# A change to a kernel

A Trainium2 kernel in raw Bass. Each change is traced through the code before it is run; then its result is given, and at the end why.

## The inputs

From the reference program:

~~~python
D_MODEL = 1024
BATCH = 1
SEQ = 512
DEPTH = 1
HEAD_DIM = 64
NORM_EPS = 1e-6
RWKV_HEADS = 8
RWKV_WIDTH = RWKV_HEADS * HEAD_DIM
LORA_DECAY = 64
LORA_AAA = 64
LORA_GATE = 128
RWKV_COLS = 3 * RWKV_WIDTH + LORA_DECAY + LORA_AAA + LORA_GATE
RWKV_SPLITS = (RWKV_WIDTH, 2 * RWKV_WIDTH, 3 * RWKV_WIDTH,
               3 * RWKV_WIDTH + LORA_DECAY, 3 * RWKV_WIDTH + LORA_DECAY + LORA_AAA)
RWKV_GN_EPS = 64e-5
CONV_WIDTH = 512
CONV_K = 3
CONV_COLS = 3 * CONV_WIDTH
ATTN_GROUPS = ((128, 1), (512, 4), (2048, 16))
HEADS_PER_GROUP = 4
ATTN_HEADS = HEADS_PER_GROUP * len(ATTN_GROUPS)
ATTN_WIDTH = ATTN_HEADS * HEAD_DIM
ATTN_COLS = 3 * ATTN_WIDTH
ATTN_OUT_WIDTH = HEADS_PER_GROUP * HEAD_DIM
ALIBI_MAX_EXP = 8.0
N_BRANCH = 3
GATE_COLS = N_BRANCH * D_MODEL
IN_COLS = RWKV_COLS + CONV_COLS + ATTN_COLS + GATE_COLS
IN_SPLITS = (RWKV_COLS, RWKV_COLS + CONV_COLS, RWKV_COLS + CONV_COLS + ATTN_COLS)
D_FF = ((8 * D_MODEL + 767) // 768) * 256
~~~

The reference program's inputs, by name, type and shape:

~~~text
x: float32 [1, 512, 1024]
norm_mix_pre: float32 [1, 1024]
norm_mix_post: float32 [1, 1024]
norm_ffn_pre: float32 [1, 1024]
norm_ffn_post: float32 [1, 1024]
w_in: float32 [1, 1024, 8704]
rwkv_mu: float32 [1, 1792]
rwkv_w0: float32 [1, 512]
rwkv_w_up: float32 [1, 64, 512]
rwkv_a0: float32 [1, 512]
rwkv_a_up: float32 [1, 64, 512]
rwkv_g_up: float32 [1, 128, 512]
rwkv_k_k: float32 [1, 512]
rwkv_k_a: float32 [1, 512]
rwkv_r_k: float32 [1, 8, 64]
rwkv_ln_w: float32 [1, 512]
rwkv_ln_b: float32 [1, 512]
conv_w: float32 [1, 3, 512]
w_branch: float32 [1, 1280, 1024]
w_out: float32 [1, 1024, 1024]
w_ffn_in: float32 [1, 1024, 5632]
w_ffn_out: float32 [1, 2816, 1024]
~~~

## The kernel

This version passes the check below. Parts that the changes do not touch are left out, as marked.

~~~python
import math
from contextlib import ExitStack
import concourse.bass as bass
from concourse import mybir
def hybrid_layer(nc, x, norm_mix_post, norm_ffn_pre, norm_ffn_post, w_in, rwkv_w_up, rwkv_a_up, rwkv_g_up,
                 rwkv_ln_w, rwkv_ln_b, w_branch, w_out, w_ffn_in, w_ffn_out, x_t, channel_params, out, spill):
    F = mybir.dt.float32
    R = mybir.dt.float32r
    I32 = mybir.dt.int32
    ALU = mybir.AluOpType
    ACT = mybir.ActivationFunctionType
    AX = mybir.AxisListType.X
    P = 128
    SEQ, D = x.shape[1], x.shape[2]
    NT = SEQ // P
    KT = D // P
# ... lines 17 to 50 left out
    N_MERGE, N_OUT, N_FIN, N_FOUT = D // SC, KT // 2, FT, FT // 2
    S_ATT = N_WIN + 1
    S_MERGE = [N_WIN] + [S_ATT + g for g in range(1, N_MERGE)]
    S_OUT = N_WIN + N_MERGE + 1
    S_FIN = S_OUT + N_OUT
    N_PLAIN = 6
    N_MIX = N_FIN - N_PLAIN
    S_FOUT = S_FIN + N_PLAIN
# ... lines 59 to 75 left out
    with ExitStack() as ctx:
# ... lines 77 to 79 left out
        def fixed(name, shape, dt=F):
# ... lines 81 to 87 left out
        a_hi = fixed("a_hi", [P, KT, SEQ], R)
        a_lo = fixed("a_lo", [P, KT, SEQ], R)
# ... lines 90 to 93 left out
        head_rows = nc.alloc_sbuf_tensor_at("head_rows", [P, 2 * P], F, offset=top[0])
# ... lines 95 to 105 left out
        def arena(name, shape, offset, dt=F):
# ... lines 107 to 197 left out
        N_FORMS = 7
        A11, S1, A12, S2, RS, S3, A22 = range(N_FORMS)
# ... lines 200 to 207 left out
        squares, row_at = arena("squares", [P, D], AT_FORM(S3))
# ... lines 209 to 216 left out
        a_norm, _ = arena("a_norm", [P, KT, SEQ], 4 * SEQ * 6)
        s_raw, _ = arena("s_raw", [P, 4, KT // 2, HALF], 4 * SEQ * 14)
        f_gate = nc.alloc_sbuf_tensor_at("f_gate", [P, SEQ], F, offset=AT_RUN)
        f_sig = nc.alloc_sbuf_tensor_at("f_sig", [P, SEQ], F, offset=AT_RUN + 4 * SEQ)
        def turned_over(name, shape, offset, dt=F):
# ... lines 222 to 230 left out
        t12_raw = nc.alloc_sbuf_tensor_at("t12_raw", [P, 2 * BLK], F, offset=AT_RUN)
# ... lines 232 to 236 left out
        ps = ctx.enter_context(nc.psum_tensor("ps", [P, 8, SEQ], F))
# ... lines 238 to 242 left out
        def sem(name):
            return ctx.enter_context(nc.semaphore(name))
# ... lines 245 to 255 left out
        win_loaded, dil_loaded, conv_loaded = sem("win_loaded"), sem("dil_loaded"), sem("conv_loaded")
# ... lines 257 to 269 left out
        turned, h_hi_ready, h_lo_ready = sem("turned"), sem("h_hi_ready"), sem("h_lo_ready")
# ... lines 271 to 281 left out
        kk_ready, sq_ready, ssq_done, ssq_ready = Signal("kk_ready"), Signal("sq_ready"), Signal("ssq_done"), Signal("ssq_ready")
        norm_ready, ops_ready, g_ready, rk_ready = Signal("norm_ready"), Signal("ops_ready"), Signal("g_ready"), Signal("rk_ready")
        toks_done, toks_ready, bonus_done = Signal("toks_done"), Signal("toks_ready"), Signal("bonus_done")
        mt_done, mt_ready = Signal("mt_done", NH // 2), Signal("mt_ready", NH // 2)
        pairs_ready, halves_ready = Signal("pairs_ready"), Signal("halves_ready")
        excess_done, excess_turned = Signal("excess_done", LEVELS - 1), Signal("excess_turned", LEVELS - 2)
        cross_done, cross_ready = Signal("cross_done"), Signal("cross_ready")
        w_done, w_ready = Signal("w_done"), Signal("w_ready")
        x_done, x_ready = Signal("x_done", 2), Signal("x_ready", 2)
        u_done, u_ready = Signal("u_done", 2), Signal("u_ready", 2)
        s_done, s_ready = Signal("s_done", 2), Signal("s_ready", 2)
        y_done = Signal("y_done", 2)
        y_mid, y_sq, y_var = Signal("y_mid"), Signal("y_sq"), Signal("y_var")
        y_std, y_ready, y_turned, y_a_ready = Signal("y_std"), Signal("y_ready"), Signal("y_turned"), Signal("y_a_ready")
        state_zero = sem("state_zero")
        y_hi_ready, y_lo_ready = sem("y_hi_ready"), sem("y_lo_ready")
        att_tile_done = sem("att_tile_done")
        att_merged, pair_merged, merged_ready = sem("att_merged"), sem("pair_merged"), sem("merged_ready")
        branch_read = sem("branch_read")
        z_tile_done, z_root, x1_ready = sem("z_tile_done"), sem("z_root"), sem("x1_ready")
        f_gate_ready, f_read = sem("f_gate_ready"), sem("f_read")
        silu_sig, f_act_ready, f_hi_ready, f_lo_ready = sem("silu_sig"), sem("f_act_ready"), sem("f_hi_ready"), sem("f_lo_ready")
        row_ready = sem("row_ready")
        class Later:
            def __init__(self, earlier, used):
# ... lines 307 to 314 stand in the diff
        lo_group_landed = [sem(f"form_lo_landed_{i}") for i in range(len(lo_groups))]
        group_of = lambda f: [f in group for group in lo_groups].index(True)
        a_normed = after_turns(xm_ready)
        s_made = after_turns(lora_ready)
        form_hi_ready = after_turns(gate_ready)
        form_neg_ready = after_turns(z_done)
        b_hi_made = after_turns(g_done)
        b_lo_made = after_turns(z_ready)
        t1_made = after_turns(sig_ready)
        t2_made = after_turns(sums_run)
        t3_made = after_turns(exps_ready)
        t4_made = after_turns(kk_ready)
        t12_hi_made = after_turns(sq_ready)
        t12_lo_made = after_turns(ssq_done)
        t4_hi_made = after_turns(ssq_ready)
        t4_lo_made = after_turns(norm_ready)
        late_hi_made = after_turns(ops_ready)
        late_neg_made = after_turns(g_ready)
        late_lo_first = after_turns(rk_ready)
        p1_done = after_turns(toks_done)
        q5_done = after_turns(toks_ready)
        c11_done = after_turns(bonus_done)
        u2_done = after_turns(pairs_ready)
        c12_done = after_turns(halves_ready)
        u3_done = after_turns(cross_done)
# ... lines 340 to 411 left out
        K1, K2 = slice(0, KT // 2), slice(KT // 2, KT)
        a_block = {A11: a_norm[:, K1, EARLY], A12: a_norm[:, K2, EARLY], A22: a_norm[:, K2, LATE]}
        s_block = {S1: s_raw[:, 0], S2: s_raw[:, 1], S3: s_raw[:, 2], RS: s_raw[:, 3]}
        form_raw = lambda f: a_block[f] if f in a_block else s_block[f]
        FORM_ORDER = [A11, A12, A22, S1, S2, S3, RS]
# ... lines 417 to 435 left out
            def link(self, ins):
                self.k += 1
                ins.then_inc(self.sem, 1)
                self.eng.wait_ge(self.sem, self.turn * self.per + self.base + self.k)
# ... lines 440 to 447 left out
        def _(sp):
# ... lines 449 to 465 left out
            for i, (k0, k1) in enumerate(PIECES):
# ... lines 467 to 484 left out
            sp.dma_start(cols(CONV_T, 3 * CJ), sd[:, SPILL_CONV:SPILL_CONV + 3 * CJ]).then_inc(conv_loaded, 16)
# ... lines 486 to 510 left out
            sp.wait_ge(pv_done, N_PAIRS)
            sp.wait_ge(spilled[1 - last], SPILLED[1 - last])
            sp.wait_ge(spilled[last], SPILLED[last] - 16)
            sp.dma_start(g_att[:, 0:KT // 2], gate[2][:, 0:KT // 2]).then_inc(g_att_loaded[0], 16)
            sp.wait_ge(spilled[last], SPILLED[last])
            sp.dma_start(g_att[:, KT // 2:KT], gate[2][:, KT // 2:KT]).then_inc(g_att_loaded[1], 16)
            load_merge(1)
            sp.wait_ge(y_lo_ready, BT)
            load_gates(0)
            load_gates(1)
            for g in range(2, N_MERGE):
                load_merge(g)
                sp.wait_ge(pair_merged, g - 1)
                load_gates(g)
            for m in range(N_OUT):
                par.b = (S_OUT + m) % 2
                load(S_OUT + m, [(half2(par.b), wo[m])])
                if m == 0:
                    sp.wait_ge(slot_used, S_ATT + 1)
                    sp.dma_start(x_in[:], x[0].rearrange("(t p) d -> p t d", p=P)).then_inc(xin_loaded, 16)
                    sp.dma_start(gain_mix[:], norm_mix_post.broadcast_to((P, D))).then_inc(gains_loaded, 16)
                if m == 1:
                    sp.wait_ge(slot_used, S_OUT)
                    sp.wait_ge(pair_merged, N_MERGE)
                    sp.dma_start(gain_pre[:], norm_ffn_pre.broadcast_to((P, D))).then_inc(gains_loaded, 16)
            wf2 = w_ffn_in[0].rearrange("(k p) (half n c) -> n half p k c", p=P, c=P, half=2)
# ... lines 537 to 545 stand in the diff
                sp.wait_ge(t4_made.sem, t4_made.base + s + 1)
                if s == 0:
                    sp.wait_ge(late_lo_first.sem, late_lo_first.base + 1)
                else:
                    sp.wait_ge(late_lo_landed[s % 2].sem, late_lo_landed[s % 2].base + 16 * ((s + 1) // 2))
            for s in range(N_MIX):
                if s < 2:
                    sp.wait_ge(lo_ready, lo_of(S_FOUT + s - 2))
                else:
                    mix_raw_free(s - 2)
                dst = w_raw[:, mix_buf(s)].rearrange("p (half k c) -> p half k c", k=KT, half=2)
                for half in range(2):
                    sp.dma_start(dst[:, half], wf2[N_PLAIN + s, half]).then_inc(mix_loaded[s % 2].sem, 16)
            for m in range(N_FOUT):
                par.b = (S_FOUT + m) % 2
                if m < 2:
                    mix_raw_free(N_MIX - 2 + m)
                load(S_FOUT + m, [(half2(par.b), wd[m])])
                if m == 1:
                    sp.wait_ge(c21_done.sem, c21_done.base + N_MIX)
                    sp.dma_start(gain_ffn[:], norm_ffn_post.broadcast_to((P, D))).then_inc(gain_ffn_loaded, 16)
            sp.wait_ge(out_stored, 16 * NT)
        def raw_value(n, i=None, stride=2):
            extra = sum(1 for m in range(S_FIN, min(n + 1, S_FOUT)) if m % 2 == n % 2)
            value = 16 * (n // 2 + n % 2 + extra)
            if i is None:
                return value
            return i * (stride // 2 * (32 if n >= S_FIN else 16)) + value
        @block.gpsimd
        def _(pool):
# ... lines 576 to 578 left out
            def low(n, b):
                pool.wait_ge(hi_ready, n + 1)
                for q in range(LO_PARTS):
                    c = slice(q * SLOT // LO_PARTS, (q + 1) * SLOT // LO_PARTS)
                    g.tensor_tensor(w_lo[:, b, c], w_raw[:, b, c], w_hi[:, b, c].bitcast(F), ALU.subtract).then_inc(lo_ready, 1)
            for i, (k0, k1) in enumerate(PIECES):
# ... lines 585 to 589 left out
                g.tensor_tensor(w_lo[:, 0, c], w_raw[:, 0, c], w_hi[:, 0, c].bitcast(F),
# ... lines 591 to 612 left out
            low(2, 0)
# ... lines 614 to 619 left out
            low(3, 1)
            for lv in range(LEVELS):
                if lv == LEVELS // 2:
                    low(4, 0)
# ... lines 624 to 638 left out
            low(5, 1)
            with pool.Fori(3, S_REST // 2 + 1, 1) as i:
                for b in range(2):
                    low(i * 2 + b, b)
# ... lines 643 to 649 left out
                                     pattern=[[1, 2 * P]], channel_multiplier=-HD))
                last = g.affine_select(out=rows, in_=rows, compare_op=ALU.is_ge, fill=0.0, base=HD - 1,
                                       pattern=[[-1, 2 * P]], channel_multiplier=HD)
                if kind < NK - 1:
                    link(last)
            last.then_inc(dist_ready, 1)
            pool.wait_ge(dist_ready, 3)
            with pool.Fori(S_REST // 2 + 1, (S_FIN + 1) // 2, 1) as i:
                for b in range(2):
                    low(i * 2 + b, b)
            def form_low(f):
                pool.wait_ge(form_neg_ready.sem, form_neg_ready.base + FORM_ORDER.index(f) + 1)
                pool.dma_start(form_lo[f][:], form_raw(f), accum_op=ALU.add).then_inc(lo_group_landed[group_of(f)], 16)
            def b_low(s):
                b = mix_buf(s)
                pool.wait_ge(b_hi_made.sem, b_hi_made.base + s + 1)
                g.tensor_tensor(w_lo[:, b, 0:2 * BLK], w_raw[:, b, 0:2 * BLK], w_hi[:, b, 0:2 * BLK].bitcast(F),
                                ALU.subtract).then_inc(b_lo_made.sem, 1)
            def t12_low(s):
                b = mix_buf(s)
                pool.wait_ge(t12_hi_made.sem, t12_hi_made.base + s + 1)
                g.tensor_tensor(w_lo[:, b, 2 * BLK:], t12_of(s)[:], w_hi[:, b, 2 * BLK:].bitcast(F),
                                ALU.subtract).then_inc(t12_lo_made.sem, 1)
            def late_low(s):
                pool.wait_ge(late_neg_made.sem, late_neg_made.base + s)
# ... lines 675 to 695 stand in the diff
            t12_low(1)
            late_low(1)
            for n in range(N_MIX - 2):
                b_low(n + 2)
                t12_low(n + 2)
                late_low(n + 2)
            low(S_FOUT, S_FOUT % 2)
            with pool.Fori((S_FOUT + 1) // 2, N_SLOTS // 2, 1) as i:
                for b in range(2):
                    low(i * 2 + b, b)
        @block.scalar
        def _(act):
            s = nc.scalar
            ch = Chain(act, act_chain)
            link = ch.link
            def high(n, loaded, b):
                act.wait_ge(raw_loaded[b], loaded)
                if not (isinstance(n, int) and n < 2):
                    act.wait_ge(slot_used, n - 1)
                s.copy(w_hi[:, b], w_raw[:, b]).then_inc(hi_ready, 1)
            def root_mean_square(src, junk, c, root, squared, n, done):
                s.activation(junk, src, ACT.Square, accum_out=stat[:, c:c + 1]).then_inc(squared, 1)
                act.wait_ge(squared, n)
                s.activation(stat[:, root:root + 1], stat[:, c:c + 1], ACT.Sqrt, bias=stat[:, S_EPS:S_EPS + 1],
                             scale=1.0 / D).then_inc(done, 1)
# ... lines 721 to 729 left out
            def high_turned(t):
                for half in range(2):
                    act.wait_ge(turned, 2 * t + half + 1)
                    s.copy(a_hi[:, 4 * half:4 * half + 4, t * P:(t + 1) * P], turned_half(t, half)).then_inc(h_hi_ready, 1)
# ... lines 734 to 736 left out
            for i, (k0, k1) in enumerate(PIECES):
# ... lines 738 to 754 left out
            for i in range(NT):
# ... lines 756 to 758 left out
                s.copy(a_hi[:, 2 * i:2 * i + 2], x_ct[:, 2 * i:2 * i + 2]).then_inc(a_hi_ready, 1)
# ... lines 760 to 951 left out
            for g in range(N_MERGE):
# ... lines 953 to 956 left out
                s.copy(a_hi[:, 2 * g:2 * g + 2], merged[:, 2 * g:2 * g + 2]).then_inc(merged_ready, 1)
# ... lines 958 to 961 left out
            z_root_of(0, 0, S_FIN)
            z_root_of(1, 0, S_FIN)
            high_turned(0)
            high(S_FIN, raw_value(S_FIN), S_FIN % 2)
            high_turned(1)
            z_root_of(2, 0, S_FIN)
            z_root_of(3, 0, S_FIN)
            high_turned(2)
            high(S_FIN + 1, raw_value(S_FIN + 1), (S_FIN + 1) % 2)
# ... lines 971 to 976 left out
            def plain_high(n):
                high(S_FIN + n, raw_value(S_FIN + n), (S_FIN + n) % 2)
            def form_high(f):
                if f in a_block:
                    act.wait_ge(a_normed.sem, a_normed.base + (2 if f == A11 else 4))
                else:
                    act.wait_ge(s_made.sem, s_made.base + (S1, S2, S3, RS).index(f) + 1)
                s.copy(form_hi[f][:], form_raw(f)).then_inc(form_hi_ready.sem, 1)
                s.activation(form_lo[f][:], form_raw(f), ACT.Copy, scale=-1.0).then_inc(form_neg_ready.sem, 1)
# ... lines 986 to 1010 left out
            def t4_high(m):
                act.wait_ge(t4_made.sem, t4_made.base + m + 1)
                if m < 2:
                    act.wait_ge(slot_used, S_FOUT)
                else:
                    act.wait_ge(c21_done.sem, c21_done.base + m - 1)
                s.copy(late_hi[:, m % 2, 2 * BLK:], t4_of(m)).then_inc(t4_hi_made.sem, 1)
# ... lines 1018 to 1026 left out
                if m < 2:
                    act.wait_ge(slot_used, S_FOUT)
                else:
                    act.wait_ge(up2_made.sem, up2_made.base + m - 1)
                s.copy(q5_sb[:, m % 2], y_ps(m)).then_inc(q5_kept.sem, 1)
            def sigmoid_1(m):
                act.wait_ge(c11_done.sem, c11_done.base + m + 1)
                if m > 0:
                    act.wait_ge(f1_made.sem, f1_made.base + m)
                s.activation(gate_1[:], c11_ps(m), ACT.Sigmoid).then_inc(sig1_ready.sem, 1)
            def sigmoid_2(m):
                act.wait_ge(c21_done.sem, c21_done.base + m + 1)
                if m > 0:
                    act.wait_ge(f_act_ready, N_PLAIN + m)
                s.activation(gate_2[:], x_ps(m), ACT.Sigmoid).then_inc(sig2_ready.sem, 1)
            def f_high(m):
                act.wait_ge(f_act_ready, 2 * m + 2)
                if m >= 2:
                    act.wait_ge(slot_used, S_FOUT + m - 1)
                else:
                    freed = (p1_done, q5_done)[m]
                    act.wait_ge(freed.sem, freed.base + N_MIX)
                s.copy(f_hi[m % 2][:], f_all[:, 2 * m:2 * m + 2]).then_inc(f_hi_ready, 1)
            def first_out_high(m):
                act.wait_ge(u2_done.sem, u2_done.base + N_MIX - 1 + m)
# ... lines 1052 to 1070 stand in the diff
            b_high(1)
            plain_sigmoid(5)
            keep_p1(0)
            late_high(0)
# ... lines 1075 to 1082 stand in the diff
                if n == 0:
                    keep_p1(1)
                if n + 2 < N_MIX:
                    b_high(n + 2)
                if 0 < n < N_MIX - 1:
                    keep_p1(n + 1)
                if n + 2 < N_MIX:
                    t12_high(n + 2)
                else:
                    first_out_high(n + 2 - N_MIX)
                if n > 0:
                    sigmoid_2(n - 1)
                if n + 1 < N_MIX:
                    t4_high(n + 1)
                    keep_q5(n + 1)
                if n + 2 < N_MIX:
                    late_high(n + 2)
                else:
                    f_high(n + 2 - N_MIX)
            sigmoid_2(N_MIX - 1)
            for m in range(2, N_FOUT):
                high(S_FOUT + m, raw_value(S_FOUT + m), (S_FOUT + m) % 2)
                f_high(m)
            for t in range(NT + 1):
                if t < NT:
# ... lines 1108 to 1112 left out
        def _(dve):
# ... lines 1114 to 1116 left out
            def add_normed(t, xin, gain, dst, done):
# ... lines 1118 to 1121 left out
                v.tensor_tensor(dst[:, t], xin[:, t], row[:], ALU.add).then_inc(done, 1)
# ... lines 1123 to 1125 left out
            link(v.tensor_scalar(params[:, C_OMKA:C_OMKA + NJ], params[:, C_KA:C_KA + NJ], -1.0, 1.0, ALU.mult, ALU.add))
            pre = [params[:, C_PRE + k:C_PRE + k + 1] for k in range(KT)]
            for k in range(KT):
                dve.wait_ge(b_hi_ready, k + 1)
                v.scalar_tensor_tensor(out=b_lo[:, k], in0=x_ct[:, k], scalar=pre[k], in1=b_hi[:, k].bitcast(F),
                                       op0=ALU.mult, op1=ALU.subtract).then_inc(b_lo_ready, 1)
                for i, (k0, k1) in enumerate(PIECES):
                    if k == k1 - 1:
# ... lines 1134 to 1139 left out
                        v.tensor_tensor(w_lo[:, 1, c], w_raw[:, 1, c], w_hi[:, 1, c].bitcast(F),
                                        ALU.subtract).then_inc(second_lo_ready if k1 < KT else lo_ready, 1 if k1 < KT else LO_PARTS)
            link(v.memset(proj[:, 0:RT, 0:PAD], 0.0))
            for k in range(1, KT):
# ... lines 1144 to 1146 left out
                v.tensor_tensor(sq_sum[:], sq_sum[:], sq_x[:, k % 2], ALU.add).then_inc(sq_added, 1)
# ... lines 1148 to 1155 left out
            def low_part(i):
                dve.wait_ge(a_hi_ready, i + 1)
                k = slice(2 * i, 2 * i + 2)
                v.tensor_tensor(a_lo[:, k], x_ct[:, k], a_hi[:, k].bitcast(F), ALU.subtract).then_inc(a_lo_ready, 1)
            MIXED_AFTER = {N_RWKV - 3: (0, 2 * NJ), N_RWKV - 2: (2 * NJ, 3 * NJ), N_RWKV - 1: (3 * NJ, RT)}
            def mix_tokens(T, j0, j1):
# ... lines 1162 to 1177 left out
                for dst, (before, now) in parts:
                    last = v.tensor_tensor(dst, dst, now, ALU.add)
                return last
            slope = [2.0 ** (-8.0 * (a + 1) / (HG * NG)) for a in range(HG * NG)]
            def window_bias():
# ... lines 1183 to 1187 left out
                for hh in range(HG):
                    last = v.scalar_tensor_tensor(out=bias_win[:, hh], in0=dist_f[:], scalar=-slope[hh],
                                                  in1=mask_f[:], op0=ALU.mult, op1=ALU.add)
                link(last)
            def dilated_bias():
# ... lines 1193 to 1199 left out
                for gi in range(1, NG):
                    mask = ahead_f if DILATION[gi] == STRIDE else skip_f
                    for hh in range(HG):
                        last = v.scalar_tensor_tensor(out=bias_dil[:, hh, (gi - 1) * P:gi * P], in0=step_f[:],
                                                      scalar=-STRIDE * slope[gi * HG + hh], in1=mask[:],
                                                      op0=ALU.mult, op1=ALU.add)
# ... lines 1206 to 1237 left out
            def later_tap(k):
                for t in range(CJ):
                    last = v.scalar_tensor_tensor(out=cols(X0 + t)[:, 0], in0=proj[:, C0 + t, k:k + SEQ], scalar=tap(k, t),
                                                  in1=cols(X0 + t)[:, 0], op0=ALU.mult, op1=ALU.add)
                last.then_inc(conv_step, 1)
            def first_taps():
                dve.wait_ge(conv_loaded, 16)
# ... lines 1245 to 1260 left out
            def rwkv(T):
# ... lines 1262 to 1273 left out
                v.tensor_tensor(sig[:, :, low_j], z[:, :, low_j], base[:, :, low_j].broadcast_to((P, 2, NJ // 2, P)), ALU.add)
                for b in range(2):
                    last = v.tensor_tensor(sig[:, :, high_j, own[b]], z[:, :, high_j, other[b]],
                                           base[:, :, high_j].broadcast_to((P, 2, NJ // 2, HD)), ALU.add)
# ... lines 1278 to 1282 left out
                link(v.tensor_tensor_scan(cum[:].rearrange("p j t -> p (j t)"), chunk_run[:],
                                          sig[:, 0].rearrange("p j t -> p (j t)"), 0.0, ALU.mult, ALU.add))
                v.tensor_tensor(prev[:], cum[:], sig[:, 0], ALU.subtract).then_inc(sums_run.sem, 1)
                link(v.tensor_tensor(k2[:], sig[:, 1], par(C_KA), ALU.mult))
                link(v.tensor_tensor(k2[:], k2[:], par(C_OMKA), ALU.add))
# ... lines 1288 to 1309 left out
                for i, pair in enumerate(MT_PAIRS):
# ... lines 1311 to 1328 left out
                v.tensor_tensor(first(0), first(0), qb[:].rearrange("p h (n b) -> p (h n) b", b=1),
                                ALU.add).then_inc(pairs_ready.sem, 1)
# ... lines 1331 to 1338 left out
                for lv in range(1, LEVELS - 1):
# ... lines 1340 to 1344 left out
                    if lv == LEVELS - 2:
                        need(excess_turned, lv - 1)
                        link(v.tensor_tensor(tt[:], tt[:], ident_pair[:].unsqueeze(1).broadcast_to((P, NH, HD)), ALU.add))
                    need(excess_done, lv)
                    for a, hs, to, landed in LANDED:
                        dst = first_half[lv](tt[to, hs]).rearrange("p h n b -> p (h n) b")
                        last = v.tensor_tensor(dst, dst, ps[landed, a, 0:P].rearrange("p (m b) -> p m b", b=1 << lv),
                                               ALU.add)
# ... lines 1353 to 1368 left out
                for c in range(2):
                    need(s_done, c)
                    for h in range(2):
                        last = v.tensor_tensor(state[own[h], :, h], state[own[h], :, h],
                                               ps[own[h], 1, 0:NJ * HD].rearrange("p (j v) -> p j v", j=NJ), ALU.add)
# ... lines 1374 to 1382 left out
                for c in range(2):
                    last = v.tensor_reduce(by_pair(small[own[c], 40:40 + NH]), y_ps[c], AX, ALU.add)
# ... lines 1385 to 1391 left out
                link(v.tensor_reduce(small[:, 48:48 + NH], y2[:], AX, ALU.add))
                v.tensor_scalar(small[:, 48:48 + NH], small[:, 48:48 + NH], 1.0 / HD, GN_EPS, ALU.mult, ALU.add).then_inc(y_var.sem, 1)
# ... lines 1394 to 1402 left out
                link(v.tensor_tensor(y1[:], y1[:], lnw[1], ALU.add))
                link(v.tensor_tensor(y1[:], y1[:], y2[:], ALU.add))
# ... lines 1405 to 1419 left out
            def softmax_input(p):
                kind = p // 2
                dve.wait_ge(scores_done, p + 1)
                for u in (2 * p, 2 * p + 1):
# ... lines 1424 to 1428 left out
                    if kind == 0:
                        v.scalar_tensor_tensor(out=pb[:, 0, P:2 * P], in0=sc[:, 0, P:2 * P], scalar=HD ** -0.5,
                                               in1=bias_win[:, hh, P:2 * P], op0=ALU.mult, op1=ALU.add)
                    t0 = 1 - kind
                    last = v.scalar_tensor_tensor(out=pb[:, t0:NT], in0=sc[:, t0:NT], scalar=HD ** -0.5,
                                                  in1=(bias_win, bias_dil)[kind][:, hh].unsqueeze(1).broadcast_to((P, NT - t0, 2 * P)),
                                                  op0=ALU.mult, op1=ALU.add)
# ... lines 1436 to 1446 left out
            def low_parts(t0, t1):
                for t in range(t0, t1):
                    dve.wait_ge(y_hi_ready, t + 1)
                    v.tensor_tensor(y_lo(t), y_part(t), y_hi(t).bitcast(F), ALU.subtract).then_inc(y_lo_ready, 1)
# ... lines 1451 to 1475 left out
            link(v.tensor_tensor(den[row4, 0], den[row4, 0], den[row4, 1], ALU.add))
# ... lines 1477 to 1479 left out
            for j in range(2):
# ... lines 1481 to 1484 left out
                v.tensor_tensor(y_c[:, j], y_c[:, j], term, ALU.add).then_inc(y_c_ready, 1)
# ... lines 1486 to 1495 left out
            for g in range(N_MERGE):
# ... lines 1497 to 1499 left out
                for br in range(2):
# ... lines 1501 to 1503 left out
                    last = v.tensor_tensor(pair, pair, tmp[:], ALU.add)
# ... lines 1505 to 1508 left out
                v.tensor_tensor(a_lo[:, 2 * g:2 * g + 2], pair, a_hi[:, 2 * g:2 * g + 2].bitcast(F), ALU.subtract).then_inc(a_lo_ready, 1)
# ... lines 1510 to 1522 left out
            def widened(t):
                dve.wait_ge(z_root, t + 1)
                for half in range(2):
                    c = slice(half * SEQ, (half + 1) * SEQ)
                    v.scalar_tensor_tensor(out=x1_wide[:, t, c], in0=x_gained[:, t, c], scalar=sigma(t), in1=z_gained[:, t % 2, c],
                                           op0=ALU.mult, op1=ALU.add).then_inc(wide_ready, 1)
            def low_turned(t):
                for half in range(2):
                    dve.wait_ge(h_hi_ready, 2 * t + half + 1)
                    c = slice(t * P, (t + 1) * P)
                    k = slice(4 * half, 4 * half + 4)
                    v.tensor_tensor(a_lo[:, k, c], turned_half(t, half), a_hi[:, k, c].bitcast(F), ALU.subtract).then_inc(h_lo_ready, 1)
            def z_to_x1(t):
                link(v.tensor_tensor(x1[:, t], z_of(t), gain_mix[:], ALU.mult))
            def x1_of(t):
                link(v.reciprocal(z_rstd(t), sigma(t)))
                v.scalar_tensor_tensor(out=x1[:, t], in0=x1[:, t], scalar=z_rstd(t), in1=x_in[:, t],
                                       op0=ALU.mult, op1=ALU.add).then_inc(x1_ready, 1)
            z_with_gains(0)
            z_to_x1(0)
            widened(0)
            x1_of(0)
            z_with_gains(1)
            z_to_x1(1)
            widened(1)
            low_turned(0)
            low_turned(1)
            z_with_gains(2)
            widened(2)
            z_with_gains(3)
            widened(3)
            low_turned(2)
            low_turned(3)
            x1_of(1)
            z_to_x1(2)
            x1_of(2)
            z_to_x1(3)
            x1_of(3)
            for t in range(NT):
                dve.wait_ge(x1_root, t + 1)
# ... lines 1563 to 1568 stand in the diff
                bank = (S_FIN + n) % 2 * 2
                dve.wait_ge(slot_used, n + S_FIN + 1)
                v.tensor_tensor(f_gate[:], ps[:, bank], row_scale[:], ALU.mult).then_inc(f_gate_ready, 1)
                v.tensor_tensor(f_all[:, n], ps[:, bank + 1], row_scale[:], ALU.mult).then_inc(f_read, 1)
                dve.wait_ge(f_read, n + 1)
                link(v.tensor_tensor(f_all[:, n], f_all[:, n], f_gate[:], ALU.mult))
                dve.wait_ge(silu_sig, n + 1)
# ... lines 1576 to 1583 stand in the diff
            def mixed_forms():
                dve.wait_ge(a_normed.sem, a_normed.base + 4)
                late_1, late_2 = a_norm[:, K1, LATE], a_norm[:, K2, LATE]
                v.tensor_tensor(s_block[S1], late_1, late_2, ALU.subtract).then_inc(s_made.sem, 1)
                dve.wait_ge(s_made.sem, s_made.base + 1)
                v.tensor_tensor(s_block[S2], s_block[S1], a_block[A11], ALU.subtract).then_inc(s_made.sem, 1)
                v.tensor_tensor(s_block[S3], a_block[A11], late_1, ALU.subtract).then_inc(s_made.sem, 1)
                dve.wait_ge(s_made.sem, s_made.base + 2)
                v.tensor_tensor(s_block[RS], s_block[S2], a_block[A12], ALU.add).then_inc(s_made.sem, 1)
            def raw_block(s, i):
# ... lines 1594 to 1600 stand in the diff
                v.tensor_tensor(t[:, 0:BLK], raw_block(s, 0), raw_block(s, 2), ALU.add).then_inc(t1_made.sem, 1)
                dve.wait_ge(t1_made.sem, t1_made.base + s + 1)
                v.tensor_tensor(t[:, BLK:], t[:, 0:BLK], raw_block(s, 3), ALU.add).then_inc(t2_made.sem, 1)
            def t3(s):
# ... lines 1605 to 1611 stand in the diff
                dve.wait_ge(t4_hi_made.sem, t4_hi_made.base + s + 1)
                v.tensor_tensor(late_lo[:, s % 2, 2 * BLK:], t4_of(s), late_hi[:, s % 2, 2 * BLK:].bitcast(F),
                                ALU.subtract).then_inc(t4_lo_made.sem, 1)
            def first_late_low():
                dve.wait_ge(late_hi_made.sem, late_hi_made.base + 1)
                v.tensor_tensor(late_lo[:, 0, 0:2 * BLK], w_raw[:, mix_buf(0), 2 * BLK:], late_hi[:, 0, 0:2 * BLK].bitcast(F),
                                ALU.subtract).then_inc(late_lo_first.sem, 1)
            def gate_of_1(s):
                dve.wait_ge(sig1_ready.sem, sig1_ready.base + s + 1)
                v.tensor_tensor(gate_1[:], c11_ps(s), gate_1[:], ALU.mult).then_inc(gate1_made.sem, 1)
            def less_u2(s):
                dve.wait_ge(u2_done.sem, u2_done.base + s + 1)
                dve.wait_ge(q5_kept.sem, q5_kept.base + s + 1)
                v.tensor_tensor(y_ps(s), q5_sb[:, s % 2], x_ps(s), ALU.subtract).then_inc(y_less.sem, 1)
            def act_1(s):
                dve.wait_ge(c12_done.sem, c12_done.base + s + 1)
                dve.wait_ge(gate1_made.sem, gate1_made.base + s + 1)
                v.tensor_tensor(f_all[:, N_PLAIN + s, EARLY], y_ps(s), gate_1[:], ALU.mult).then_inc(f1_made.sem, 1)
            def up_of_2(s):
                dve.wait_ge(u3_done.sem, u3_done.base + s + 1)
                if s > 0:
                    dve.wait_ge(f_act_ready, N_PLAIN + s)
                v.tensor_tensor(up_2[:], q5_sb[:, s % 2], x_ps(s), ALU.subtract).then_inc(up2_made.sem, 1)
            def act_2(s):
                dve.wait_ge(sig2_ready.sem, sig2_ready.base + s + 1)
                v.tensor_tensor(gate_2[:], x_ps(s), gate_2[:], ALU.mult).then_inc(gate2_made.sem, 1)
                dve.wait_ge(gate2_made.sem, gate2_made.base + s + 1)
                dve.wait_ge(up2_made.sem, up2_made.base + s + 1)
                dve.wait_ge(f1_made.sem, f1_made.base + s + 1)
                v.tensor_tensor(f_all[:, N_PLAIN + s, LATE], up_2[:], gate_2[:], ALU.mult).then_inc(f_act_ready, 1)
            def f_low(m):
                dve.wait_ge(f_hi_ready, m + 1)
# ... lines 1644 to 1676 stand in the diff
                    t4(n + 2)
                act_1(n)
                up_of_2(n)
                if n + 2 >= N_MIX:
                    f_low(n + 2 - N_MIX)
            act_2(N_MIX - 1)
            for m in range(2, N_FOUT):
                f_low(m)
            dve.wait_ge(gain_ffn_loaded, 16)
            for t in range(NT):
                add_normed(t, x1, gain_ffn, x1, row_ready)
        @block.tensor
        def _(pe):
            t_ = nc.tensor
            def three(dst, w0, w1, a0, a1, first, last):
                t_.matmul(dst, w0, a0, start=first, stop=False)
                t_.matmul(dst, w0, a1, start=False, stop=False)
                return t_.matmul(dst, w1, a0, start=False, stop=last)
            def part_ready(n, q):
                pe.wait_ge(lo_ready, lo_of(n, q))
            def by_channel(n, b, bank, ahi, alo, col_tiles=(0, 1)):
                wh = w_hi[:, b].rearrange("p (k c) -> p k c", k=KT)
                wl = w_lo[:, b].rearrange("p (k c) -> p k c", k=KT)
                for m in col_tiles:
                    c = slice(m * P, (m + 1) * P)
# ... lines 1702 to 1718 left out
            def turn_wide(t):
                for half in range(2):
                    pe.wait_ge(wide_ready, 2 * t + half + 1)
                    if t >= 2:
                        pe.wait_ge(h_lo_ready, (0, 0, 1, 5)[t] + half)
# ... lines 1724 to 1738 left out
            for i, (k0, k1) in enumerate(PIECES):
# ... lines 1740 to 1755 left out
            for n in range(2, N_RWKV):
# ... lines 1757 to 1760 left out
                ahi, alo = (b_hi, b_lo) if n < N_UNSCALED else (a_hi, a_lo)
# ... lines 1762 to 1764 left out
            def rwkv(T):
# ... lines 1766 to 1773 left out
                def fill_steps(count):
                    for _ in range(count):
# ... lines 1776 to 1784 left out
                        a = (a_lo if step == 1 else a_hi)[:, kt]
# ... lines 1786 to 1921 left out
            def fill_left(count):
                for _ in range(count):
# ... lines 1924 to 1935 left out
                    a = (a_lo if step == 1 else a_hi)[:, kt]
# ... lines 1937 to 1960 left out
            def turn_probs(u):
# ... lines 1962 to 1964 left out
                for i, (n, k, g) in enumerate(blocks(u // HG)):
# ... lines 1966 to 1968 left out
            def outputs(p):
# ... lines 1970 to 1976 left out
                for i, (n, k, g) in enumerate(bl):
# ... lines 1978 to 2071 left out
            def out_unit(m, t, ks=(0, 1)):
                return by_token(S_OUT + m, (S_OUT + m) % 2, lambda k: a_hi[:, 2 * m + k], lambda k: a_lo[:, 2 * m + k],
# ... lines 2074 to 2095 left out
            def first_ffn(tokens, col, ks):
                b = S_FIN % 2
# ... lines 2098 to 2100 left out
                for k in ks:
                    if tokens.start == 0 and col == 0 and k % 2 == 0:
                        part_ready(S_FIN, k // 2)
                    last = three(ps[:, 2 * b + col, tokens], wh[:, k, c], wl[:, k, c], a_hi[:, k, tokens], a_lo[:, k, tokens],
# ... lines 2105 to 2107 left out
            pe.wait_ge(h_lo_ready, 4)
# ... lines 2109 to 2114 left out
            pe.wait_ge(h_lo_ready, 2 * NT)
            first_ffn(late, 0, range(KT))
            first_ffn(late, 1, range(KT)).then_inc(slot_used, 1)
            n, par = S_FIN + 1, (S_FIN + 1) % 2
            by_channel(n, par, 2 * par, a_hi, a_lo, (0,))
# ... lines 2120 to 2123 left out
            by_channel(n, par, 2 * par, a_hi, a_lo, (1,)).then_inc(slot_used, 1)
            for n in range(2, N_PLAIN):
                pe.wait_ge(f_read, n - 1)
                by_channel(n + S_FIN, (S_FIN + n) % 2, 2 * ((S_FIN + n) % 2), a_hi, a_lo).then_inc(slot_used, 1)
# ... lines 2128 to 2142 left out
            def p1(s):
                form_ready(s, A11)
# ... lines 2145 to 2149 left out
                early_product(s, x_ps(s), 0, A11, True).then_inc(p1_done.sem, 1)
# ... lines 2151 to 2163 left out
            def c12(s):
                form_ready(s, RS)
# ... lines 2166 to 2170 left out
                late_product(s, y_ps(s), 1, RS).then_inc(c12_done.sem, 1)
            def u3(s):
                form_ready(s, S3)
                late_product(s, x_ps(s), 0, S3).then_inc(u3_done.sem, 1)
# ... lines 2175 to 2186 left out
            for s in range(N_MIX - 1):
# ... lines 2188 to 2195 left out
            s = N_MIX - 1
# ... lines 2197 to 2199 left out
            pe.wait_ge(gate1_made.sem, gate1_made.base + N_MIX)
# ... lines 2201 to 2203 left out
            pe.wait_ge(gate2_made.sem, gate2_made.base + N_MIX - 1)
            ffn_out(0, 0, True)
            c21(s)
            pe.wait_ge(f1_made.sem, f1_made.base + N_MIX)
            ffn_out(0, 3, True)
            pe.wait_ge(gate2_made.sem, gate2_made.base + N_MIX)
# ... lines 2210 to 2239 left out
~~~

## The check

Each version is built for the chip and then run in the instruction-level simulator with its race detector on. The run must end, and the outputs must be finite and agree with the reference within bounds. A version can fail by a data race, a semaphore race, a deadlock, NaN or inf, wrong values, a read of memory that it has not written, or a refusal by the build. The simulator fills memory that was never written with NaN and refuses most reads of bytes that still belong to an earlier tile. The race detector takes semaphore waits and drains, with what follows from them, as order. Queue order serves between TensorE's matmuls and transposes, except in the row-tile case below; on another engine it does not order a compute instruction's write after an earlier compute instruction's read, whatever the distance. It also counts as data races, when nothing orders them, two engines on one PSUM bank and 32-partition quadrant, reads included; two matmuls from different row tiles of one tiling mode into one bank and quadrant; and two Pool instructions in which different Q7 cores both read or both write the same 16 partitions, the cores being counted from each operand's start partition. A wait on an engine's compute instruction covers its earlier compute instructions. Most reads of SBUF or PSUM bytes last written under another tensor's name are refused, padding included.

## Change 1, to the kernel above

~~~diff
--- before.py
+++ after.py
@@ -307,8 +307,6 @@
                 self.sem, self.base = earlier, used
         def after_turns(signal):
             return Later(signal.sem, NT * signal.per)
-        a_copied = Later(conv_loaded, 16)
-        a_summed = [Later(sem(f"a_summed_{i}"), 0) for i in range(2)]
         mix_loaded = [Later(second_loaded[i], 16) for i in range(2, 4)]
         late_lo_landed = [Later(sem(f"late_lo_landed_{i}"), 0) for i in range(2)]
         lo_groups = [[A11, A12], [A22], [S1], [S2, RS, S3]]
@@ -537,9 +535,6 @@
             for n in range(N_PLAIN):
                 par.b = (S_FIN + n) % 2
                 dst = w_raw[:, par.b].rearrange("p (k half c) -> p k half c", k=KT, half=2)
-                if n == 2:
-                    sp.wait_ge(h_hi_ready, 2 * NT)
-                    sp.dma_start(a_norm[:], a_hi[:].bitcast(F)).then_inc(a_copied.sem, 16)
                 load(S_FIN + n, [(dst[:, :, 0], wf2[n, 0]), (dst[:, :, 1], wf2[n, 1])])
             def mix_raw_free(s):
                 sp.wait_ge(b_lo_made.sem, b_lo_made.base + s + 1)
@@ -675,21 +670,17 @@
                 pool.dma_start(late_lo[:, s % 2, 0:2 * BLK], w_raw[:, mix_buf(s), 2 * BLK:],
                                accum_op=ALU.add).then_inc(late_lo_landed[s % 2].sem, 16)
             low(S_FIN + 1, (S_FIN + 1) % 2)
-            pool.wait_ge(a_copied.sem, a_copied.base + 16)
-            pool.wait_ge(h_lo_ready, 2 * NT)
-            for half, k in enumerate((K1, K2)):
-                pool.dma_start(a_norm[:, k], a_lo[:, k].bitcast(F), accum_op=ALU.add).then_inc(a_summed[half].sem, 16)
             low(S_FIN + 2, (S_FIN + 2) % 2)
+            form_low(A11)
             low(S_FIN + 3, (S_FIN + 3) % 2)
-            form_low(A11)
             form_low(A12)
             form_low(A22)
             low(S_FIN + 4, (S_FIN + 4) % 2)
             form_low(S1)
             form_low(S2)
-            low(S_FIN + 5, (S_FIN + 5) % 2)
             form_low(S3)
             form_low(RS)
+            low(S_FIN + 5, (S_FIN + 5) % 2)
             b_low(0)
             t12_low(0)
             b_low(1)
@@ -1052,19 +1043,19 @@
                 high(S_FOUT + m, raw_value(S_FOUT + m), (S_FOUT + m) % 2)
             plain_sigmoid(0)
             plain_high(2)
+            form_high(A11)
             plain_sigmoid(1)
             plain_high(3)
-            form_high(A11)
             form_high(A12)
             form_high(A22)
             plain_sigmoid(2)
             plain_high(4)
             form_high(S1)
             form_high(S2)
+            form_high(S3)
+            form_high(RS)
             plain_sigmoid(3)
             plain_high(5)
-            form_high(S3)
-            form_high(RS)
             plain_sigmoid(4)
             b_high(0)
             t12_high(0)
@@ -1075,8 +1066,8 @@
             t12_high(1)
             keep_q5(0)
             sigmoid_1(0)
+            t4_high(0)
             late_high(1)
-            t4_high(0)
             for n in range(N_MIX):
                 if n > 0:
                     sigmoid_1(n)
@@ -1563,6 +1554,11 @@
                 link(v.tensor_tensor(x_root(t), x_root(t), sigma(t), ALU.mult))
                 link(v.reciprocal(x_root(t), x_root(t)))
                 v.tensor_scalar(row_diag[:, t], ident[:], x_root(t), None, ALU.mult).then_inc(diag_ready, 1)
+            dve.wait_ge(h_lo_ready, 2 * NT)
+            for j in range(KT // 2):
+                k = slice(2 * j, 2 * j + 2)
+                last = v.tensor_tensor(a_norm[:, k], a_hi[:, k].bitcast(F), a_lo[:, k].bitcast(F), ALU.add)
+            link(last)
             dve.wait_ge(rows_spread, 1)
             link(v.tensor_copy(row_scale[:], ps[:, 4]))
             def plain_act(n):
@@ -1576,8 +1572,6 @@
                 v.tensor_tensor(f_all[:, n], f_all[:, n], f_sig[:], ALU.mult).then_inc(f_act_ready, 1)
                 dve.wait_ge(f_act_ready, n + 1)
             def norm(j):
-                if j % 2 == 0:
-                    dve.wait_ge(a_summed[j // 2].sem, a_summed[j // 2].base + 16)
                 k = slice(2 * j, 2 * j + 2)
                 v.tensor_tensor(a_norm[:, k], a_norm[:, k], row_scale[:].unsqueeze(1).broadcast_to((P, 2, SEQ)),
                                 ALU.mult).then_inc(a_normed.sem, 1)
@@ -1594,7 +1588,7 @@
                 return w_raw[:, mix_buf(s), i * BLK:(i + 1) * BLK]
             def t12(s):
                 dve.wait_ge(mix_loaded[s % 2].sem, mix_loaded[s % 2].base + 32 * (s // 2 + 1))
-                if s > 1:
+                if s > 2:
                     dve.wait_ge(t12_lo_made.sem, t12_lo_made.base + s)
                     dve.wait_ge(t4_made.sem, t4_made.base + s)
                 t = t12_of(s)
@@ -1605,7 +1599,7 @@
                 v.tensor_tensor(raw_block(s, 2), raw_block(s, 2), raw_block(s, 3), ALU.add).then_inc(t3_made.sem, 1)
             def t4(s):
                 dve.wait_ge(t2_made.sem, t2_made.base + s + 1)
-                if s > 1:
+                if s > 2:
                     dve.wait_ge(t4_lo_made.sem, t4_lo_made.base + s)
                 v.tensor_tensor(t4_of(s), t12_of(s)[:, BLK:], raw_block(s, 1), ALU.add).then_inc(t4_made.sem, 1)
             def t4_low(s):
@@ -1644,33 +1638,41 @@
                 v.tensor_tensor(f_lo[m % 2][:], f_all[:, 2 * m:2 * m + 2], f_hi[m % 2][:].bitcast(F),
                                 ALU.subtract).then_inc(f_lo_ready, 1)
             plain_act(0)
+            norm(0)
+            norm(1)
             plain_act(1)
-            for j in range(4):
-                norm(j)
+            norm(2)
+            norm(3)
+            mixed_forms()
             plain_act(2)
-            mixed_forms()
             plain_act(3)
             dve.wait_ge(lo_group_landed[group_of(S1)], 16)
             t12(0)
             t3(0)
-            plain_act(4)
             dve.wait_ge(lo_group_landed[group_of(RS)], 16 * len(lo_groups[group_of(RS)]))
             t4(0)
+            plain_act(4)
             t12(1)
             t3(1)
             t4(1)
             plain_act(5)
             first_late_low()
-            for n in range(N_MIX):
+            gate_of_1(0)
+            less_u2(0)
+            t4_low(0)
+            t12(2)
+            t3(2)
+            act_1(0)
+            up_of_2(0)
+            t4(2)
+            t4_low(1)
+            for n in range(1, N_MIX):
                 gate_of_1(n)
                 less_u2(n)
                 if n + 2 < N_MIX:
                     t12(n + 2)
                     t3(n + 2)
-                if n > 0:
-                    act_2(n - 1)
-                else:
-                    t4_low(0)
+                act_2(n - 1)
                 if n + 1 < N_MIX:
                     t4_low(n + 1)
                 if n + 2 < N_MIX:
~~~

### Trace

1. Hunks in order.
 - `a_copied` and the `a_summed` semaphores go.
 - SP loses the DMA a_hi → a_norm.
 - Pool loses two accumulating DMAs into a_norm; `form_low(A11)` moves before `low(S_FIN + 3)`, and `low(S_FIN + 5)` moves after S3 and RS.
 - ACT: `form_high(A11)` comes earlier, S3 and RS come before `plain_sigmoid(3)`, and `t4_high(0)` comes before `late_high(1)`.
 - DVE: the sum a_hi + a_lo into a_norm is added; `norm` loses its wait.
 - The guards in `t12` and `t4` become `s > 2`.
 - The plain-unit order changes, and trip 0 of the mix loop is peeled, with `t4(2)` before `t4_low(1)`.

2. Constants: D_FF = 11*256 = 2816. With FT taken as 2816/128 = 22 (its definition is left out), N_MIX = 16. A weight slot for one s is 2*8*128 = 2048 floats, and it holds four blocks, so BLK = 512.

3. Is the new sum ordered after its inputs? It waits `h_lo_ready` for 2*NT = 8. The last `low_turned(3)` gives 8, and each of its parts waited `h_hi_ready` up to 8. So every a_hi copy on ACT and every a_lo write on DVE is covered. The operands are 32-bit SBUF views with the same start partition, so they are legal for DVE.

4. Does a_norm overwrite arena bytes that are still being read? The printed guard of the removed SP copy was `h_hi_ready` at 8, plus SP's own history. DVE now holds that same value through `low_turned(3)`, and it has also passed `x1_root` for all four t, later than the x1 work. The older occupants' names are left out. On the printed waits the write comes no earlier than the old DMA relative to ACT and to PE's turned reads.

5. Is the in-place normalization safe? Four sums are issued, then `link(last)` waits on the last, which covers the other three. `norm(0)` and `norm(1)` raise a_normed to base+2, `norm(2)` and `norm(3)` to base+4. `form_high(A11)` needs +2 and reads K1 = k 0..3, exactly the first two. A12 and A22 need +4, and `mixed_forms` waits for +4. The two removed waits had no other printed user.

6. Do the form counters keep their order? ACT issues A11, A12, A22, S1, S2, S3, RS, which equals `FORM_ORDER`. Pool issues the same order, so `form_neg_ready` values 1..7 mean the same forms. The DMA groups are unchanged.

7. Can the reordered plain section deadlock?
 - ACT after `plain_sigmoid(0)`: `plain_high(2)` needs slot_used S_FIN+1, unit 0. `form_high(A11)` needs two norms, which follow `plain_act(0)` on DVE. That closes.
 - `plain_sigmoid(1)` serves `plain_act(1)`; then norms 2 and 3 and `mixed_forms` release A12, A22 and later S1..RS. Neither these norms nor `mixed_forms` depends on `plain_act(2)`.
 - Pool `low(S_FIN + 4)` needs `plain_high(4)`, which needs slot_used S_FIN+3, unit 2. Unit 2 needs f_read 1.
 - Pool then does S1..RS, whose ACT copies precede `plain_sigmoid(3)`.
 - DVE reaches the RS wait after `plain_act(3)`, and nothing that RS needs comes after that wait on DVE.
 - `t12(0)` needs mix load 0, which waits only for the low parts of unit S_FIN+4. Load 1 needs `low(S_FIN + 5)`; its high part needs unit 3, and `plain_act(4)` is not required. No cycle appears.

8. Does removing the s = 2 guard in `t12` expose `t12_of(2)`? The accessor is left out, but `t12_raw` is [P, 1024] fp32 at AT_RUN: 4096 bytes, exactly f_gate (2048) plus f_sig (2048). In the version before the change `t12(0)` and `t12(1)` stood before `plain_act(5)`, which writes f_gate, and their readers on Pool come late. So trips 0 and 1 cannot live in `t12_raw`; their buffers lie elsewhere. The wait on S1's group before `t12(0)` suggests s_raw space, [P, 4*256] per form, also 1024 floats. Trip 2 is then plausibly the first use of `t12_raw`.

9. Is that first use ordered after f_gate and f_sig? `plain_act(5)` waits `silu_sig` 6, after ACT's f_gate read, and ends with `f_act_ready` 6, which covers DVE's f_sig read. So `t12(2)` is safe there. `t12(3)` has s = 3 and still waits t12_lo_made at base+3 and t4_made at base+3.

10. If the t12 buffer were instead that of trip 1, is Pool's `t12_low(1)` covered? `t4_low(0)` waits `t4_hi_made` +1, which covers ACT's earlier `t12_high(1)`, but no printed wait covers the Pool read. This closes only through step 8's overlap argument. The address map of lines 232 to 236 is unseen.

11. `t4(2)` now runs before `t4_low(1)`. What if `t4_of(2)` were `t4_of(1)`? Then trip 1's data would be lost. `t4(1)` never waited for `t4_low(0)`, so trips 0 and 1 are separate. If the accessor alternates, `t4(2)` meets trip 0's buffer: `t4_low(0)` waited for `t4_high(0)`, and `t4(2)` waits t2_made at base+3, from an instruction issued after `t4_low(0)`, which covers its read. If trip 2 has a third buffer, that is free too. Only a buffer shared by 1 and 2 fails, and no printed line shows one.

12. Peeled trip by hand.
 - `t4_low(0)` needs `t4_high(0)`, which ACT issues before its loop after t4_made +1 and slot_used S_FOUT; all plain units supply that.
 - `t12(2)` needs mix_loaded[0] at base+64. Load 2 needs `mix_raw_free(0)`: b_lo_made 1, t4_made 1, late_lo_first 1, all issued earlier.
 - `act_1(0)` and `up_of_2(0)` need c12 and u3 of trip 0, whose printed inputs are the RS and S3 forms and earlier data. The PE order inside its loop is left out.
 - `t4_low(1)` needs `t4_high(1)`, behind `t12_high(2)`, which the already issued `t12(2)` meets.

13. Middle trip n = 1: `t12(3)` needs `t12_low(2)` on Pool, after `late_low(1)`, fed by ACT's `late_high(1)` before the loop. `t4_low(2)` needs `t4_high(2)`, which needs c21_done 1 and stands after `sigmoid_2(0)`. `act_2(0)` precedes it on DVE. `t4(3)` waits t4_lo_made at base+3. At n = 15 no t12 or t4 runs, and `act_2(14)` then `act_2(15)` keep f_act_ready at 6+15 and 6+16.

14. Moving `t4_high(0)` ahead of `late_high(1)`: it writes late_hi[:, 0, 1024:], while late_high(1) concerns trip 1. Only one engine increments each counter involved, so no semaphore is shared anew.

15. Weighing: no fault follows from the printed lines. The riskiest new access is `t4(2)` with `t12(2)` before `t4_low(1)`. The AT_RUN overlap plus plain_act(5)'s `dve.wait_ge(f_act_ready, n + 1)` closes the t12 half, and `dve.wait_ge(t2_made.sem, t2_made.base + s + 1)` closes the t4 half unless trips 1 and 2 share bytes. The forecast is a pass, with the unseen accessors as the remaining doubt.

Verdict before the run: it passes the check (chance of passing: 76 in 100).

### Result

The version passed the check.

## Why change 1 passed

A near version deadlocked:

~~~text
DeadlockException: Deadlock detected!
simulate(): machine quiescent with 44 timeline(s) still parked — deadlock:
  core 0 I-1583: parked on SemWait { wait: SyncWait { sync_type: semaphore, id: 192, ant_name: Some("sums_run"), wait_mode: sem_ge_imm, wait_value: Some(8), wait_reg: None }, receive_overhead_ns: 4 }
  core 0 I-3190: parked on SemWait { wait: SyncWait { sync_type: semaphore, id: 198, ant_name: Some("norm_ready"), wait_mode: sem_ge_imm, wait_value: Some(6), wait_reg: None }, receive_overhead_ns: 7 }
[cut]
~~~

From that version to this one:

~~~diff
--- before.py
+++ after.py
@@ -1589,5 +1589,5 @@
             def t12(s):
                 dve.wait_ge(mix_loaded[s % 2].sem, mix_loaded[s % 2].base + 32 * (s // 2 + 1))
-                if s > 1:
+                if s > 2:
                     dve.wait_ge(t12_lo_made.sem, t12_lo_made.base + s)
                     dve.wait_ge(t4_made.sem, t4_made.base + s)
@@ -1600,5 +1600,5 @@
             def t4(s):
                 dve.wait_ge(t2_made.sem, t2_made.base + s + 1)
-                if s > 1:
+                if s > 2:
                     dve.wait_ge(t4_lo_made.sem, t4_lo_made.base + s)
                 v.tensor_tensor(t4_of(s), t12_of(s)[:, BLK:], raw_block(s, 1), ALU.add).then_inc(t4_made.sem, 1)
~~~

The version holds because `t4(2)` no longer waits for work queued behind it. The peeled trip issues `t4(2)` and then `t4_low(1)`, both on the Vector queue. `t4_low(s)` is the only printed code that raises `t4_lo_made`, once per trip.

Under `if s > 1`, `t4(2)` waits for `t4_lo_made.base + 2`, the increment of `t4_low(1)`, which stands after it on the same in-order queue. The Vector engine then waits on itself. `t4_lo_made` is `after_turns(norm_ready)` with base 4, so the parked wait `norm_ready` at 6 names exactly this increment; the message does not print the engine, and another consumer of `t4_low(1)` would park on the same value. `sums_run` at 8 is `t2_made` base + 4, the result of `t12(3)`, which the stuck queue never reaches; its waiter is likely ACT's `t12_high(3)`.

`if s > 2` removes the wait for trip 2. At s = 3, `t4(3)` needs base + 3, and `t4_low(2)` is issued before it in trip n = 1. Before the change, `t4_low(1)` preceded `t4(2)`, so the wait could be met.

The `t12` guard is not what the message shows: its s = 2 waits name work that does not depend on `t4(2)`. Dropping both guards is safe only if trip 2 has bytes of its own or freed bytes. The accessors are left out; the race detector's pass supports this.

On a chip. No chip run of this version is shown, and a pass in the simulator leaves that open.

The trace in hindsight. The forecast was right. Steps 11 to 13 decided it: they follow `t4(2)` past `t4_low(1)`, and step 13 sets `t4(3)` at base + 3 behind `t4_low(2)`. What is missing is the reason for the `t4` guard edit: with `s > 1`, the new order makes `t4(2)` wait for a later instruction of its own queue. The trace treated the edit only as lost protection. Steps 4, 8, 10 and 11 rest on left-out address maps and accessors, step 12 on the PE order, and step 8's "plausibly the first use of `t12_raw`" is a guess. The clean run leaves no race or wrong value on trips 1 and 2, but does not print the map.

To carry over. When a producer and a guarded writer swap places on one in-order queue, compute the guard's value for the first trip: the increment it names must be issued before the wait, and if the guard is dropped instead, check that the bytes are free.
